# A change to a kernel

A Trainium2 kernel in raw Bass. Each change is traced through the code before it is run; then its result is given, and at the end why.

## The inputs

From the reference program:

~~~python
D_MODEL = 1024
BATCH = 1
SEQ = 256
DEPTH = 1
DEC_BATCH = 1
DEC_SEQ = 1024
PAST_LEN = 512
GRID_W = 64
D_CONV = 512
CONV_WIDTH = 31
N_HEADS_NA = 8
HEAD_DIM = 64
D_ATTN = N_HEADS_NA * HEAD_DIM
NA_ROWS_MAX = 8
NA_COLS = 16
N_EXPERTS = 16
D_EXPERT = 2048
EC_CAPACITY = 2
N_MOD = 6
EPS = 1e-6
D_IN = 2 * D_CONV + 3 * D_ATTN + 2 * D_MODEL
kernel_name = "hybrid_conformer_natten_ec_diffusion_step"
_drawn_inputs = setup_inputs
def setup_inputs(seed: int = 0) -> dict:
    key = jax.random.key(seed)
    ks = jax.random.split(key, 24)
    def nrm(k, shape, scale):
        return jax.random.normal(k, shape, jnp.float32) * scale
    L = DEPTH
    return {
        'x_prompt': nrm(ks[0], (BATCH, SEQ, D_MODEL), 1.0),
        'x_sample': nrm(ks[1], (DEC_BATCH, DEC_SEQ, D_MODEL), 1.0),
        'cache_ctx_k': nrm(ks[2], (DEC_BATCH, L, PAST_LEN, N_HEADS_NA, HEAD_DIM), 1.0),
        'cache_ctx_v': nrm(ks[3], (DEC_BATCH, L, PAST_LEN, N_HEADS_NA, HEAD_DIM), 1.0),
        'c': nrm(ks[4], (DEC_BATCH, D_MODEL), 1.0),
        'c_ctx': nrm(ks[5], (D_MODEL,), 1.0),
        'w_ada': nrm(ks[6], (L, D_MODEL, N_MOD * D_MODEL), 0.5 * D_MODEL ** -0.5),
        'b_ada': nrm(ks[7], (L, N_MOD * D_MODEL), 0.02),
        'norm1_g': 1.0 + nrm(ks[8], (L, D_MODEL), 0.02),
        'w_in': nrm(ks[9], (L, D_MODEL, D_IN), D_MODEL ** -0.5),
        'conv_dw_w': nrm(ks[10], (L, CONV_WIDTH, D_CONV), CONV_WIDTH ** -0.5),
        'conv_dw_b': nrm(ks[11], (L, D_CONV), 0.02),
        'conv_ln_g': 1.0 + nrm(ks[12], (L, D_CONV), 0.02),
        'conv_ln_b': nrm(ks[13], (L, D_CONV), 0.02),
        'w_conv_pw': nrm(ks[14], (L, D_CONV, D_MODEL), D_CONV ** -0.5),
        'na_rpb': nrm(ks[15], (L, N_HEADS_NA, 2 * NA_ROWS_MAX - 1, 2 * NA_COLS - 1), 0.1),
        'w_attn_o': nrm(ks[16], (L, D_ATTN, D_MODEL), D_ATTN ** -0.5),
        'w_out': nrm(ks[17], (L, D_MODEL, D_MODEL), D_MODEL ** -0.5),
        'norm2_g': 1.0 + nrm(ks[18], (L, D_MODEL), 0.02),
        'w_router': nrm(ks[19], (L, D_MODEL, N_EXPERTS), D_MODEL ** -0.5),
        'w_gate_e': nrm(ks[20], (L, N_EXPERTS, D_MODEL, D_EXPERT), D_MODEL ** -0.5),
        'w_up_e': nrm(ks[21], (L, N_EXPERTS, D_MODEL, D_EXPERT), D_MODEL ** -0.5),
        'w_down_e': nrm(ks[22], (L, N_EXPERTS, D_EXPERT, D_MODEL), D_EXPERT ** -0.5),
        'final_g': 1.0 + nrm(ks[23], (D_MODEL,), 0.02),
    }
def setup_inputs(seed=0):
    import zlib
    import numpy as np
    out = dict(_drawn_inputs(seed))
    spreads = {}
    factors = {'cache_ctx_k': 6.553,
     'cache_ctx_v': 5.582,
     'norm1_g': 3.104,
     'conv_dw_b': 8.0,
     'conv_ln_g': 8.0,
     'conv_ln_b': 8.0,
     'na_rpb': 174.183,
     'norm2_g': 7.209,
     'final_g': 23.729}
    for name, (base, spread) in spreads.items():
        noise = np.random.default_rng([zlib.crc32(name.encode()), seed]).standard_normal(out[name].shape)
        drawn = base * np.exp(spread * noise) if base else spread * noise
        out[name] = __import__('jax').numpy.asarray(drawn.astype(out[name].dtype))
    for name, factor in factors.items():
        out[name] = (out[name] * factor).astype(out[name].dtype)
    return out
~~~

## The kernel

This version passes the check below. Parts that the changes do not touch are left out, as marked.

~~~python
from contextlib import ExitStack
import numpy as np
import concourse.bass as bass
from concourse import mybir
ALU = mybir.AluOpType
ACT = mybir.ActivationFunctionType
F32 = mybir.dt.float32
F32R = mybir.dt.float32r
U32 = mybir.dt.uint32
AX_X = mybir.AxisListType.X
ds = bass.ds
P = 128
D = 1024
KD = D // P
TS, TP = 1024, 256
T = TS + TP
NT = T // P
GRID_W = 64
ROWS = TS // GRID_W
PAST = 512
DC = 512
KC = DC // P
TAPS = 31
PAD = TAPS // 2
DH = 64
HEADS = 8
# ... lines 27 to 32 left out
MASKED = -1e30
RPB_R, RPB_C = 15, 31
SLOTS = 14
# ... lines 36 to 40 left out
PAIRS = []
# ... lines 42 to 45 left out
def window_masks():
# ... lines 47 to 49 left out
    col = np.where((kc >= start) & (kc < start + 16), 0.0, MASKED).astype(np.float32)
# ... lines 51 to 54 left out
def backbone(nc, A, O):
    ctx = ExitStack()
    with ctx:
        def sem(name):
            return ctx.enter_context(nc.semaphore(name))
        arena_at = -(-nc.sbuf_base // 32) * 32
        arena = ctx.enter_context(nc.sbuf_tensor("arena", [P, 53120], F32))
        def at(off, *dims):
            n = int(np.prod(dims))
            v = arena[:, off:off + n]
            if len(dims) == 1:
                return v
            names = "abcd"[:len(dims)]
            return v.rearrange(f"p ({' '.join(names)}) -> p {' '.join(names)}",
                               **{k: d for k, d in zip(names, dims)})
        def rounded_at(name, off, *dims):
            v = nc.alloc_sbuf_tensor_at(name, [P, int(np.prod(dims))], F32R, offset=arena_at + 4 * off)
            return v[:, :].rearrange("p (a b) -> p a b", a=dims[0])
# ... lines 73 to 79 stand in the diff
        hT = at(HT, KD, T)
        conv = at(CONV, KC, CONV_W)
        glu = at(GLU, KC, GLU_W)
        qT = at(Q, KC, T)
        kT = at(K, KC, T)
        vtok = at(V, NT, DC)
        xin = at(K, NT, D)
        ws = [at(R + 2048 * i, KD, 256) for i in range(4)]
        sg = at(R + 8192, 2, 512)
        sq = [at(R + 7168, KC, 512), at(R + 2048, KC, 512)]
        rs = at(GLU + 2944, T)
        bias = [[(at(GLU + 2944 * i + 1472 * h, SLOTS, GRID_W), at(GLU + 2944 * i + 1472 * h + 896, 9, GRID_W))
# ... lines 92 to 101 stand in the diff
        wm = [at(R + 3072 * i, 24, P) for i in range(2)]
        w_up = [rounded_at(f"w_up{i}", R + 6144 + 2048 * i, 16, P) for i in range(2)]
        w_down = [rounded_at(f"w_down{i}", R + 3072 * i, 16, P) for i in range(2)]
# ... lines 105 to 144 left out
        C = R + 10240
        def const(*dims):
            nonlocal C
            v = at(C, *dims)
            C += int(np.prod(dims))
            return v
        ident, ones = const(P), const(P)
# ... lines 152 to 156 left out
        dw = const(KC, TAPS)
        wr = const(KD, NE)
        ss, std, rstd = const(NT), const(NT), const(NT)
        eps = const(1)
# ... lines 161 to 175 stand in the diff
        modrow = at(C + P + DC, 2, 256)
        braw = at(C, 2, SLOTS, GRID_W)
        mask = at(C + 2 * SLOTS * GRID_W, 10, GRID_W)
        gs = [at(GLU + 4096, 2, 512), at(C, 2, 512)]
# ... lines 180 to 193 left out
        rpbp = nc.dram_tensor("rpbp", (RP + NR + RP,), F32, kind="Internal")
        rpbp_ap = rpbp.ap()
        w_in = A["w_in"][0].rearrange("(k p) n -> p k n", p=P)
        w_ada = A["w_ada"][0].rearrange("(k p) n -> p k n", p=P)
# ... lines 198 to 207 left out
        ws_in = [sem(f"ws_in{i}") for i in range(4)]
        wm_in = [sem(f"wm_in{i}") for i in range(2)]
        slot_in = [sem(f"slot_in{i}") for i in range(6)]
        bias_in, b14_ok = sem("bias_in"), sem("b14_ok")
# ... lines 212 to 220 left out
        pads, u_ready, sg_ok, u_free, qk_free = (sem(n) for n in ("pads", "u_ready", "sg_ok", "u_free", "qk_free"))
        v_ready, v_done = sem("v_ready"), sem("v_done")
        chain = sem("chain")
        conv_done = sem("conv_done")
# ... lines 225 to 232 stand in the diff
        wh_ok, wl_ok, hh_ok, hl_ok = sem("wh_ok"), sem("wl_ok"), sem("hh_ok"), sem("hl_ok")
# ... lines 234 to 239 left out
        xhat_out, state_out, y_out = sem("xhat_out"), sem("state_out"), sem("y_out")
# ... lines 241 to 245 left out
        ht_ready, hhi_ok, hlo_ok = sem("ht_ready"), sem("hhi_ok"), sem("hlo_ok")
# ... lines 247 to 303 stand in the diff
        @block.sync
        def _(sp):
            def vec(name, row):
                n = int(np.prod(A[name].shape)) // P
                flat = A[name]
                while len(flat.shape) > 1:
                    flat = flat[0]
                sp.dma_start(rows[row:row + n, :], flat.rearrange("(k p) -> k p", p=P)).then_inc(rows_in, 16)
            for name, key in (("c", "c"), ("c_ctx", "ctx"), ("norm1_g", "n1"), ("norm2_g", "n2"), ("b_ada", "bada"),
                              ("conv_dw_b", "dwb"), ("conv_ln_g", "lng"), ("conv_ln_b", "lnb")):
                vec(name, CV[key])
            sp.dma_start(dwr[0:TAPS, :], A["conv_dw_w"][0]).then_inc(dwr_in, 16)
# ... lines 316 to 329 stand in the diff
            sp.dma_start(rpbp_ap[RP + NR:].rearrange("(a b) -> a b", a=1), eps_zero[0:1, 0:RP]).then_inc(rpb_done, 16)
            sp.dma_start(rpbp_ap[RP:RP + NR].rearrange("(a b) -> a b", a=HEADS),
                         A["na_rpb"][0].rearrange("h r c -> h (r c)")).then_inc(rpb_done, 16)
            for j in range(8):
# ... lines 334 to 336 left out
                n0 = 2 * DC * (j // 4) + P * (j % 4)
                ws_load(j % 2, w_in, n0, n0 + DC)
# ... lines 339 to 345 stand in the diff
            sp.wait_ge(dw_ok, 1)
            sp.wait_ge(colv_ok, 1)
            sp.dma_start(mask, A["window_masks"]).then_inc(mask_in, 16)
            def load_bias(hp):
                for h in range(2):
                    for half in range(2):
                        off = RP + (1 - half) * RPB_C + 15 - (GRID_W - 1)
                        src = bass.AP(rpbp, off + (2 * hp + h) * RPB_R * RPB_C,
                                      [[1, GRID_W], [RPB_C, SLOTS], [1, GRID_W]])
                        sp.dma_start(braw[64 * half:64 * half + 64, h, :, :], src).then_inc(bias_in, 16)
# ... lines 356 to 360 left out
            sp.dma_start(O["state_k"][0, 0].rearrange("(t p) h d -> p t (h d)", p=P), kst).then_inc(state_out, 16)
            sp.wait_ge(v_done, 20)
            sp.dma_start(O["state_v"][0, 0].rearrange("(t p) h d -> p t (h d)", p=P), vtok[:, 8:10, :]).then_inc(state_out, 16)
            sp.wait_ge(ln_var, 2)
            sp.dma_start(vc, A["cache_ctx_v"][0, 0].rearrange("(t p) h d -> p t (h d)", p=P)).then_inc(vc_in, 16)
# ... lines 366 to 380 stand in the diff
                with sp.Fori(0, 3) as i:
# ... lines 382 to 445 left out
        def _(pool):
            nc.gpsimd.memset(ident, 0.0).then_inc(idents, 1)
            nc.gpsimd.memset(ones, 1.0).then_inc(idents, 1)
# ... lines 449 to 451 left out
            nc.gpsimd.affine_select(out=ident, in_=ident, compare_op=ALU.not_equal, fill=1.0, base=0,
                                    pattern=[[-1, P]], channel_multiplier=1).then_inc(idents, 1)
# ... lines 454 to 492 stand in the diff
                    nc.gpsimd.indirect_dma_start(
                        out=xg[0:cap, i, :], out_offset=None, in_=xhat,
                        in_offset=bass.IndirectOffsetOnAxis(ap=gidx[0:cap, i:i + 1].bitcast(U32), axis=0)).then_inc(gathered, 16)
            def scatter(e):
                pool.wait_ge(ye_ok, e * 3 + 3)
                pool.wait_ge(sidx_ok, e + 1)
                pool.sem_inc(pool_turn, 1)
                nc.gpsimd.indirect_dma_start(
                    out=yacc, out_offset=bass.IndirectOffsetOnAxis(ap=sidx[:, 0:1].bitcast(U32), axis=0),
                    in_=ye, in_offset=None, compute_op=ALU.add).then_inc(scattered, 16)
                nc.gpsimd.indirect_dma_start(
                    out=yacc.rearrange("t (n c) -> (t n) c", n=4),
                    out_offset=bass.IndirectOffsetOnAxis(ap=sidx[:, 1:2].bitcast(U32), axis=0),
                    in_=yep, in_offset=None, compute_op=ALU.add).then_inc(scattered, 16)
# ... lines 507 to 514 left out
        def _(pe):
            def mm(out, lhsT, rhs, start, stop):
                return nc.tensor.matmul(out, lhsT, rhs, start=start, stop=stop)
            def tr(out, in_, n):
                return nc.tensor.transpose(out, in_, ident[0:n, 0:n])
# ... lines 520 to 600 left out
            for tc, (t0, n) in enumerate(TOK):
# ... lines 602 to 605 left out
                if tc < 2:
                    for h in (2 * tc, 2 * tc + 1):
                        if h < 2:
                            pe.wait_ge(ks_done, h + 1)
                        else:
                            pe.wait_ge(kc_done, h - 1)
                        for t in range(PAST // P):
                            last = tr(bank[6 + h % 2][:, P * t:P * t + P], kraw[:, t, P * h:P * h + P], P)
                        last.then_inc(kc_ready, 1)
            pe.wait_ge(kc_done, 4)
# ... lines 616 to 681 stand in the diff
                        pe.wait_ge(wm_in[s], i * 64 + (256 * tc + 64))
                        pe.wait_ge(m_free, i * 2 + (8 * tc + s + 1))
                        for which, k0, src, c0 in ((2, 16, conv, CONV_AT[tc]), (3, 20, qT, t0)):
# ... lines 685 to 855 left out
        def _(act):
# ... lines 857 to 936 left out
            for t in range(2):
                act.wait_ge(ks_ready, t + 1)
                A_(kst[:, t, :], bank[6 + t][:, :], ACT.Copy).then_inc(ks_done, 1)
# ... lines 940 to 948 left out
            for tc, (t0, n) in enumerate(TOK):
                c0 = CONV_AT[tc]
                for k in range(KC):
                    act.wait_ge(ln_norm, 4 * tc + k + 1)
                    last = A_(conv[:, k, c0:c0 + n], conv[:, k, c0:c0 + n], ACT.Silu, scale=colv[:, CV["lng"] + k:CV["lng"] + k + 1],
# ... lines 954 to 1002 stand in the diff
            def sigmoids(s, n, before):
                act.wait_ge(m_ready, before + 1)
# ... lines 1005 to 1012 stand in the diff
                    A_(h_up[q][:, :, 0:n], hT[:, 2 * q:2 * q + 2, t0:t0 + n], ACT.Copy).then_inc(hh_ok, 1)
# ... lines 1014 to 1082 left out
            def xe_leave(e, c0, c1):
                for c in range(c0, c1):
                    act.wait_ge(tin_ready, e * 16 + 8)
                    A_(xeT[:, c, :], bank[c // 4][:, P * (c % 4):P * (c % 4) + P], ACT.Identity,
                       bias=sh2[:, c, 0:1], scale=A2[:, c, 0:1]).then_inc(xe_act, 1)
# ... lines 1088 to 1149 left out
        def _(dve):
            V_ = nc.vector
            steps = [0]
# ... lines 1153 to 1218 left out
            base = steps[0]
# ... lines 1220 to 1231 left out
            for tc, (t0, n) in enumerate(TOK):
                c0 = CONV_AT[tc]
                dve.wait_ge(ln_sum, tc + 1)
                for k in range(KC):
                    V_.scalar_tensor_tensor(out=conv[:, k, c0:c0 + n], in0=bank[2 * tc][:, 0:n], scalar=-1.0 / DC,
                                            in1=conv[:, k, c0:c0 + n], op0=ALU.mult, op1=ALU.add).then_inc(ln_mid, 1)
            for tc, (t0, n) in enumerate(TOK):
# ... lines 1239 to 1243 left out
                for k in range(KC):
                    V_.tensor_tensor(conv[:, k, c0:c0 + n], conv[:, k, c0:c0 + n], rs[:, t0:t0 + n], ALU.mult).then_inc(ln_norm, 1)
            dve.wait_ge(ada_copied, 26)
# ... lines 1247 to 1313 stand in the diff
            def gated(s, t0, n, c, before):
# ... lines 1315 to 1317 left out
                last.then_inc(m_free, 1)
                dve.wait_ge(m_free, before + 3)
                V_.tensor_tensor(merged[:, ds(c, 1), t0:t0 + n].rearrange("p a n -> p (a n)"),
                                 gs[s][:, 0, 0:n], gs[s][:, 1, 0:n], ALU.add).then_inc(m_done, 1)
# ... lines 1322 to 1418 left out
            src = [affT[0:GP, 0:TS // 2], work[0:GP, :]]
# ... lines 1420 to 1548 left out
~~~

## The check

Each version is built for the chip and then run in the instruction-level simulator with its race detector on. The run must end, and the outputs must be finite and agree with the reference within bounds. A version can fail by a data race, a semaphore race, a deadlock, NaN or inf, wrong values, a read of memory that it has not written, or a refusal by the build. The simulator fills memory that was never written with NaN and refuses most reads of bytes that still belong to an earlier tile.

## Change 1, to the kernel above

~~~diff
--- before.py
+++ after.py
@@ -73,7 +73,8 @@
         def plain_at(name, off, *dims):
             v = nc.alloc_sbuf_tensor_at(name, [P, int(np.prod(dims))], F32, offset=arena_at + 4 * off)
             return v[:, :].rearrange("p (a b) -> p a b", a=dims[0])
-        bank = [ctx.enter_context(nc.psum_tensor(f"bank{i}", [P, 512], F32)) for i in range(8)]
+        psum = ctx.enter_context(nc.psum_tensor("bank", [P, 8 * 512], F32))
+        bank = [psum[:, 512 * i:512 * i + 512] for i in range(8)]
         HT, CONV, GLU = 0, 10240, 15480
         Q, K, V = 21400, 26520, 31640
         R = 36760
@@ -92,10 +93,8 @@
                  for h in range(2)] for i in range(2)]
         kcT = at(R, KC, PAST)
         vc = at(R + 2048, PAST // P, DC)
-        S = at(R + 4096, 2, 576)
-        Pr = at(R + 5248, 2, 1088)
-        PT = at(R + 7424, 2, 1152)
-        qz = at(R + 9728, 4, P)
+        PT = at(R + 4096, 2, 9 * P)
+        Ploc = [[at(R + 6400 + 1152 * i + 576 * h, 576) for h in range(2)] for i in range(2)]
         kraw = at(R + 4096, PAST // P, DC)
         kst = at(R + 6144, 2, DC)
         merged = at(K, KD, T)
@@ -161,15 +160,16 @@
         small = const(3, 16)
         marks = const(16)
         eps_zero = const(64)
-        otok = const(2, P)
-        mx, nmx, sums = const(2, 3), const(2), const(4, 2)
-        rsum, rinv = const(4), const(4)
+        mx, nmx, sums = const(2, 2, 2), const(2, 2), const(2, 2, 2)
+        rsum = const(2, 2)
+        rinv, over = const(2, P), const(2, P)
         lg, aff = const(NT, NE), const(NT, NE)
         gT, iT = const(2, NE), const(2, NE + 1)
         gidx, sidx = const(2), const(2)
         GP = 2 * 32 + NE
         vals, valsR, idxu = const(P), const(P), const(P)
         idxf, idxfR = const(P), const(P)
+        Pctx = [[at(R + 8704, PAST), at(R + 9216, PAST)], [at(R + 9728, PAST), at(C - 5 * P, PAST)]]
         half_off, quarter = const(1), const(1)
         iP = const(NE)
         rows, dwr = at(C, P), at(C + P, DC)
@@ -225,8 +225,8 @@
         kc_ready, kc_done, ks_ready, ks_done = sem("kc_ready"), sem("kc_done"), sem("ks_ready"), sem("ks_done")
         ln_sum, ln_mid, ln_sq, ln_var, ln_std, ln_norm, ln_done = (
             sem(n) for n in ("ln_sum", "ln_mid", "ln_sq", "ln_var", "ln_std", "ln_norm", "ln_done"))
-        bias_ok, qz_ok = sem("bias_ok"), sem("qz_ok")
-        s_ready, s_added, nmax_ok, p_ok = sem("s_ready"), sem("s_added"), sem("nmax_ok"), sem("p_ok")
+        bias_ok = sem("bias_ok")
+        s_loc, s_ctx, s_added, c_max, nmax_ok, p_ok = (sem(n) for n in ("s_loc", "s_ctx", "s_added", "c_max", "nmax_ok", "p_ok"))
         tg_ready, tg_act, tg_dve, o_done = sem("tg_ready"), sem("tg_act"), sem("tg_dve"), sem("o_done")
         m_ready, m_sig, m_done = sem("m_ready"), sem("m_sig"), sem("m_done")
         up6, down6 = sem("up6"), sem("down6")
@@ -247,57 +247,44 @@
         pr_ready, pv_ok, pt_ready, psil_ok, hp_ok = (sem(n) for n in ("pr_ready", "pv_ok", "pt_ready", "psil_ok", "hp_ok"))
         ye_ok, sidx_ok, scattered = sem("ye_ok"), sem("sidx_ok"), sem("scattered")
         sq8, std8, y_ok = sem("sq8"), sem("std8"), sem("y_ok")
-        pe_turn, pool_turn = sem("pe_turn"), sem("pool_turn")
-        m_free, vv_ready, s_part, sum_ok, rinv_ok = (sem(n) for n in ("m_free", "vv_ready", "s_part", "sum_ok", "rinv_ok"))
+        pool_turn = sem("pool_turn")
+        m_free, vv_ready, sum_ok, rinv_ok = (sem(n) for n in ("m_free", "vv_ready", "sum_ok", "rinv_ok"))
         rinv6, router = sem("rinv6"), sem("router")
-        UNITS = []
-        for i, (r0, nr, sl) in enumerate(PAIRS):
-            UNITS += [(i, r0 * GRID_W, nr, sl, hd) for hd in range(2)]
-        for i in range(TP // P):
-            UNITS += [(len(PAIRS) + i, TS, 0, 0, hd) for hd in range(2)]
-        NU = len(UNITS)
-        LOCAL_UNITS = 2 * len(PAIRS)
-        def blocks(u):
-            qt, tok, nr, _, _ = UNITS[u]
+        HP = HEADS // 2
+        TILES = [(i, r0 * GRID_W, nr, sl) for i, (r0, nr, sl) in enumerate(PAIRS)]
+        TILES += [(len(PAIRS) + i, TS, 0, 0) for i in range(TP // P)]
+        NTL = len(TILES)
+        NP = HP * NTL
+        LOC = [TILES[g % NTL][2] > 0 for g in range(NP)]
+        NLOC = sum(LOC)
+        LOC0 = [sum(LOC[:g]) for g in range(NP + 1)]
+        def groups(g):
+            nr = TILES[g % NTL][2]
             if nr == 0:
-                return [[(b * P, P, ("v", tok // P + b)) for b in range(TP // P)]]
-            g = [[(b * P, P, ("v", tok // P + b)) for b in range(4)],
-                 [(576 + b * P, P, ("c", b)) for b in range(4)]]
-            if nr == 9:
-                g.append([(512, GRID_W, ("v", tok // P + 4))])
-            return g
-        GROUPS = []
-        def order():
-            out = [("S", 0)]
-            for u in range(NU):
-                if u + 1 < NU:
-                    out.append(("S", u + 1))
-                if u >= 1:
-                    out.append(("V", u - 1))
-                out.append(("T", u))
-                if u >= 3 and u % 2:
-                    out.append(("O", (u - 3) // 2))
-            out += [("V", NU - 1), ("O", NU // 2 - 1)]
-            return out
-        ORDER = order()
-        for kind, n in ORDER:
-            if kind == "T":
-                GROUPS += [("P", n, g) for g in range(len(blocks(n)))]
-            if kind == "O":
-                GROUPS.append(("O", n, 0))
-        NG = len(GROUPS)
-        assert NG % 3 == 0, NG
-        BY_DVE = [k == "P" and g == 0 for k, _, g in GROUPS]
-        NG_DVE, NG_ACT = sum(BY_DVE), NG - sum(BY_DVE)
-        def group_done_at(eng, hh, par, i):
-            n = sum(x == BY_DVE[i] for x in BY_DVE[:i + 1])
-            if BY_DVE[i]:
-                eng.wait_ge(tg_dve, hh * (2 * NG_DVE) + (par * NG_DVE + n))
-            else:
-                eng.wait_ge(tg_act, hh * (2 * NG_ACT) + (par * NG_ACT + n))
-        def groups_before(eng, hh, par):
-            eng.wait_ge(tg_dve, hh * (2 * NG_DVE) + par * NG_DVE)
-            eng.wait_ge(tg_act, hh * (2 * NG_ACT) + par * NG_ACT)
+                return [("P", True), ("R", False)]
+            return [("LA", True), ("CA", False), ("LB", True), ("CB", True), ("R", False)]
+        GROUPS = [(g, kind, by_dve) for g in range(NP) for kind, by_dve in groups(g)]
+        GROUP_AT = {(g, kind): i for i, (g, kind, _) in enumerate(GROUPS)}
+        RING = []
+        for g in range(NP):
+            RING += [(g, kind) for kind, _ in groups(g)] + [(g, "O")]
+        RING_AT = {use: i for i, use in enumerate(RING)}
+        NG_DVE = sum(by_dve for _, _, by_dve in GROUPS)
+        NG_ACT = len(GROUPS) - NG_DVE
+        def ring_bank(use):
+            return bank[5 + RING_AT[use] % 3]
+        def group_done(eng, g, kind):
+            i = GROUP_AT[g, kind]
+            by_dve = GROUPS[i][2]
+            eng.wait_ge(tg_dve if by_dve else tg_act, sum(d == by_dve for _, _, d in GROUPS[:i + 1]))
+        def ring_free(eng, use):
+            i = RING_AT[use] - 3
+            if i >= 0:
+                g, kind = RING[i]
+                if kind == "O":
+                    eng.wait_ge(o_done, g + 1)
+                else:
+                    group_done(eng, g, kind)
         block = ctx.enter_context(nc.Block())
         def tile_groups():
             return [(c, tc) for tc in range(3) for c in range(KD)]
@@ -316,14 +303,17 @@
             def ws_load(s, src, n0, n1):
                 sp.dma_start(ws[s][:, :, 0:P], src[:, :, ds(n0, P)]).then_inc(ws_in[s], 16)
                 sp.dma_start(ws[s][:, :, P:2 * P], src[:, :, ds(n1, P)]).then_inc(ws_in[s], 16)
+            def ada_load(s, n0):
+                for k0 in range(0, KD, 4):
+                    sp.dma_start(ws[s][:, k0:k0 + 4, :], w_ada[:, k0:k0 + 4, ds(n0, 2 * P)]).then_inc(ws_in[s], 16)
             for s in range(4):
-                ws_load(s, w_ada, 256 * s, 256 * s + P)
+                ada_load(s, 256 * s)
                 if s < 3:
                     x_rows = A["x_sample"][0, 512 * s:512 * s + 512] if s < 2 else A["x_prompt"][0]
                     sp.dma_start(xin[:, 4 * s:min(4 * s + 4, NT), :], x_rows.rearrange("(t p) d -> p t d", p=P)).then_inc(x_in[s], 16)
             for s in range(4):
                 sp.wait_ge(ada_ready, s + 1)
-                ws_load(s, w_ada, 1024 + 256 * s, 1024 + 256 * s + P)
+                ada_load(s, 1024 + 256 * s)
             sp.dma_start(wr, A["w_router"][0].rearrange("(k p) n -> p k n", p=P)).then_inc(wr_in, 16)
             sp.wait_ge(rpb_zero, 1)
             sp.dma_start(rpbp_ap[0:RP].rearrange("(a b) -> a b", a=1), eps_zero[0:1, 0:RP]).then_inc(rpb_done, 16)
@@ -339,7 +329,7 @@
                 for a in range(2):
                     n = 8 + 2 * j + a
                     sp.wait_ge(ada_ready, n - 1)
-                    ws_load(2 + a, w_ada, 256 * n, 256 * n + P)
+                    ada_load(2 + a, 256 * n)
             for jj in range(2):
                 sp.wait_ge(u_ready, 6 * (7 + jj))
                 ws_load(jj, w_in, 2048 + 256 * jj, 2048 + 256 * jj + P)
@@ -366,15 +356,15 @@
             for hp in range(1, 4):
                 sp.wait_ge(b14_ok, 2 * hp)
                 load_bias(hp)
-            sp.wait_ge(o_done, 4 * NU // 2)
-            sp.wait_ge(tg_act, 4 * NG_ACT)
-            sp.wait_ge(tg_dve, 4 * NG_DVE)
+            sp.wait_ge(o_done, NP)
+            sp.wait_ge(tg_act, NG_ACT)
+            sp.wait_ge(tg_dve, NG_DVE)
             sp.wait_ge(state_out, 32)
             def wm_load(s, n0):
                 for k0, nk, src in ((0, 8, w_in[:, :, ds(n0 + 2560, P)]), (8, 8, w_in[:, :, ds(n0 + 3584, P)]),
                                     (16, 4, w_pw[:, :, ds(n0, P)]), (20, 4, w_ao[:, :, ds(n0, P)])):
                     sp.dma_start(wm[s][:, k0:k0 + nk, :], src).then_inc(wm_in[s], 16)
-            sp.wait_ge(vv_ready, 4 * NU)
+            sp.wait_ge(vv_ready, NP)
             wm_load(0, 0)
             wm_load(1, P)
             for tc in range(3):
@@ -454,39 +444,52 @@
             nc.gpsimd.memset(eps_zero[0:1, :], 0.0).then_inc(rpb_zero, 1)
             nc.gpsimd.memset(glu, 0.0).then_inc(pads, 1)
             pool.wait_ge(conv_done, 1)
-            nc.gpsimd.memset(qz, 0.0).then_inc(qz_ok, 1)
-            pool.wait_ge(qz_ok, 1)
-            pool.wait_ge(qk_free, 15)
             pool.wait_ge(mask_in, 16)
-            for hh in range(2):
-                for par in range(2):
-                    pool.wait_ge(bias_in, hh * 128 + (64 * par + 64))
-                    if hh == 0 and par == 1:
+            def bias_rows(hp, h):
+                m = mask[:, 0:1, :].to_broadcast((P, SLOTS, GRID_W))
+                nc.gpsimd.tensor_tensor(bias[hp % 2][h][0], braw[:, h, :, ::-1], m, ALU.add).then_inc(b14_ok, 1)
+            def bias_nine(hp, h):
+                b14, b9 = bias[hp % 2][h]
+                pool.wait_ge(b14_ok, 2 * hp + h + 1)
+                if h == 0:
+                    nc.gpsimd.tensor_tensor(b9, b14[:, 2:11, :], mask[:, 1:10, :], ALU.add).then_inc(bias_ok, 1)
+                else:
+                    nc.gpsimd.tensor_tensor(b9[:, 1:9, :], b14[:, 2:10, :], mask[:, 1:9, :], ALU.add).then_inc(bias_ok, 1)
+                    nc.gpsimd.tensor_tensor(b9[:, 0:1, :], b14[:, 10:11, :], mask[:, 9:10, :], ALU.add).then_inc(bias_ok, 1)
+            pool.wait_ge(bias_in, 64)
+            for h in range(2):
+                bias_rows(0, h)
+            for h in range(2):
+                bias_nine(0, h)
+            for g in range(NP):
+                hp, i = divmod(g, NTL)
+                pool.wait_ge(p_ok, 2 * g + 2)
+                if g >= 2:
+                    group_done(pool, g - 2, "R")
+                if LOC[g]:
+                    nc.gpsimd.tensor_tensor(rsum[:, g % 2, :], sums[:, g % 2, :, 0], sums[:, g % 2, :, 1], ALU.add).then_inc(sum_ok, 1)
+                else:
+                    nc.gpsimd.tensor_copy(rsum[:, g % 2, :], sums[:, g % 2, :, 1]).then_inc(sum_ok, 1)
+                pool.wait_ge(sum_ok, g + 1)
+                nc.gpsimd.tensor_tensor(rinv[:, g % 2, :].rearrange("p (a n) -> p a n", a=2), ones.rearrange("p (a n) -> p a n", a=2),
+                                        rsum[:, g % 2, :].unsqueeze(2).to_broadcast((P, 2, DH)), ALU.divide).then_inc(rinv_ok, 1)
+                if hp + 1 < HP and i == 1:
+                    pool.wait_ge(bias_in, 64 * hp + 128)
+                    if hp == 0:
                         pool.wait_ge(ln_norm, 12)
-                    pool.wait_ge(qz_ok, (2 * hh + par) * NU + 1)
-                    for h in range(2):
-                        m = mask[:, 0:1, :].to_broadcast((P, SLOTS, GRID_W))
-                        nc.gpsimd.tensor_tensor(bias[par][h][0], braw[:, h, :, ::-1], m, ALU.add).then_inc(b14_ok, 1)
-                    pool.wait_ge(b14_ok, hh * 4 + (2 * par + 2))
-                    for h in range(2):
-                        b14, b9 = bias[par][h]
-                        nc.gpsimd.tensor_tensor(b9, b14[:, 2:11, :], mask[:, 1:10, :], ALU.add).then_inc(bias_ok, 1)
-                    for u in range(NU):
-                        qt, _, _, _, hd = UNITS[u]
-                        if hh or par or u >= 4:
-                            pool.wait_ge(s_ready, (2 * hh + par) * NU + u - 3)
-                        if u == 0:
-                            pool.wait_ge(bias_ok, hh * 4 + (2 * par + 2))
-                        pool.wait_ge(qz_ok, (2 * hh + par) * NU + u + 1)
-                        half = slice(64 * hd, 64 * hd + 64)
-                        nc.gpsimd.tensor_copy(qz[half, u % 4, :],
-                                              qT[half, 2 * hh + par, qt * P:qt * P + P]).then_inc(qz_ok, 1)
+                    else:
+                        pool.wait_ge(s_added, 2 * LOC0[NTL * hp])
+                    bias_rows(hp + 1, 0)
+                if hp + 1 < HP and i == 2:
+                    bias_rows(hp + 1, 1)
+                if hp + 1 < HP and i in (3, 4):
+                    bias_nine(hp + 1, i - 3)
             pool.wait_ge(xhat_out, 16 * NT)
             for tc, (_, n) in enumerate(TOK):
                 pool.wait_ge(x1_out[tc], 16 * (n // P))
             def gather(e):
                 pool.wait_ge(gidx_ok, e + 1)
-                if not isinstance(e, int):
+                if e > 0:
                     pool.wait_ge(tin_ready, e * 16)
                 pool.sem_inc(pool_turn, 1)
                 for i, cap in enumerate((CAP_S, CAP_P)):
@@ -616,66 +619,90 @@
             pe.wait_ge(ln_mid, 12)
             pe.wait_ge(ln_std, 3)
             pe.wait_ge(vc_in, 16)
-            SL, SC, TB, OB = (0, 1), (2, 3), (4, 5, 6), 7
-            def head_pair(t, tile_of, hp):
-                return t[:, ds(hp, 1), tile_of].rearrange("p a n -> p (a n)")
-            with pe.Fori(0, 2) as hh:
-                for par in range(2):
-                    hp = hh * 2 + par
-                    su = hh * (2 * NU) + par * NU
-                    sl_ = hh * (2 * LOCAL_UNITS) + par * LOCAL_UNITS
-                    gcount = 0
-                    for kind, u in ORDER:
-                        qt, tok, nr, _, hd = UNITS[min(u, NU - 1)]
-                        if kind == "S":
-                            pe.wait_ge(qz_ok, su + (u + 2))
-                            if u >= 2:
-                                pe.wait_ge(p_ok, su + (u - 1))
-                            if nr:
-                                if u >= 1:
-                                    pe.wait_ge(s_added, sl_ + u)
-                                w = nr * GRID_W // 2
-                                for b in range(2):
-                                    mm(bank[SL[b]][:, 0:w], qz[:, u % 4, :], head_pair(kT, slice(tok + b * w, tok + b * w + w), hp), True, True)
-                                last = mm(bank[SC[u % 2]][:, 0:PAST], qz[:, u % 4, :], head_pair(kcT, slice(0, PAST), hp), True, True)
-                            else:
-                                last = mm(bank[SC[u % 2]][:, 0:TP], qz[:, u % 4, :], head_pair(kT, slice(TS, T), hp), True, True)
-                            last.then_inc(s_ready, 1)
-                        if kind == "T":
-                            pe.wait_ge(p_ok, su + (u + 1))
-                            for g in blocks(u):
-                                if gcount >= 3:
-                                    group_done_at(pe, hh, par, gcount - 3)
-                                elif gcount == 0 and par:
-                                    groups_before(pe, hh, par)
-                                if g[0][1] < P:
-                                    pe.sem_inc(pe_turn, 1)
-                                for b, (col, n, _) in enumerate(g):
-                                    last = tr(bank[TB[gcount % 3]][0:n, P * b:P * b + P], Pr[:, u % 2, col:col + n], P)
-                                last.then_inc(tg_ready, 1)
-                                gcount += 1
-                        if kind == "V":
-                            g0 = GROUPS.index(("P", u, 0))
-                            flat = [(i, b, blk) for i, g in enumerate(blocks(u)) for b, blk in enumerate(g)]
-                            if hd == 0:
-                                pe.wait_ge(o_done, hh * NU + (par * NU // 2 + u // 2))
-                            seen = -1
-                            for m, (i, b, (col, n, (src, st))) in enumerate(flat):
-                                if i != seen:
-                                    group_done_at(pe, hh, par, g0 + i)
-                                    seen = i
-                                vsrc = vc if src == "c" else vtok
-                                last = mm(bank[OB][:, DH * hd:DH * hd + DH], PT[0:n, u % 2, P * (4 * i + b):P * (4 * i + b) + P],
-                                          vsrc[0:n, st, ds(hp * P + DH * hd, DH)], m == 0, m == len(flat) - 1)
-                            last.then_inc(vv_ready, 1)
-                        if kind == "O":
-                            pe.wait_ge(o_done, hh * NU + (par * NU // 2 + u + 1))
-                            group_done_at(pe, hh, par, gcount - 3)
-                            tr(bank[TB[gcount % 3]][:, 0:P], otok[:, u % 2, :], P).then_inc(tg_ready, 1)
-                            gcount += 1
-                groups_before(pe, hh, 2)
-            pe.wait_ge(tg_act, 4 * NG_ACT)
-            pe.wait_ge(tg_dve, 4 * NG_DVE)
+            HALF = (slice(0, DH), slice(DH, P))
+            def scores_local(g):
+                hp = g // NTL
+                qt, tok, nr, _ = TILES[g % NTL]
+                if LOC0[g]:
+                    pe.wait_ge(s_added, 2 * LOC0[g])
+                q = [qT[HALF[h], hp, P * qt:P * qt + P] for h in range(2)]
+                k = [kT[HALF[h], hp, tok:tok + nr * GRID_W] for h in range(2)]
+                if nr == 9:
+                    mm(bank[1][:, 0:64], q[0], k[0][:, 512:576], True, True)
+                last = mm(bank[2][:, :], q[1], k[1][:, 0:512], True, True)
+                last = mm(bank[0][:, :], q[0], k[0][:, 0:512], True, True)
+                if nr == 9:
+                    last = mm(bank[1][:, 448:512], q[1], k[1][:, 512:576], True, True)
+                last.then_inc(s_loc, 1)
+            def scores_context(g):
+                hp = g // NTL
+                qt, tok, nr, _ = TILES[g % NTL]
+                if g:
+                    pe.wait_ge(p_ok, 2 * g)
+                for h in range(2):
+                    keys = kcT[HALF[h], hp, :] if nr else kT[HALF[h], hp, TS:T]
+                    last = mm(bank[3 + h][:, 0:PAST if nr else TP], qT[HALF[h], hp, P * qt:P * qt + P], keys, True, True)
+                last.then_inc(s_ctx, 1)
+            def turn_weights(g):
+                nr = TILES[g % NTL][2]
+                for kind, _ in groups(g):
+                    h = 1 if kind[1:] == "B" or kind == "P" else 0
+                    pe.wait_ge(p_ok, 2 * g + (2 if kind in ("R", "P") else h + 1))
+                    ring_free(pe, (g, kind))
+                    out = ring_bank((g, kind))
+                    if kind == "P":
+                        for h in range(2):
+                            for b in range(2):
+                                last = tr(out[:, 256 * h + P * b:256 * h + P * b + P], Pctx[g % 2][h][:, P * b:P * b + P], P)
+                    elif kind == "R":
+                        if nr == 9:
+                            tr(out[0:64, 0:P], Ploc[g % 2][0][:, 512:576], P)
+                            tr(out[0:64, P:2 * P], Ploc[g % 2][1][:, 0:64], P)
+                        pe.wait_ge(rinv_ok, g + 1)
+                        last = mm(out[:, 2 * P:3 * P],
+                                  rinv[:, g % 2, :], ident, True, True)
+                    else:
+                        src = Pctx[g % 2][h]
+                        if kind[0] == "L":
+                            src = Ploc[g % 2][h][:, 64:576] if nr == 9 and h else Ploc[g % 2][h][:, 0:512]
+                        for b in range(4):
+                            last = tr(out[:, P * b:P * b + P], src[:, P * b:P * b + P], P)
+                    last.then_inc(tg_ready, 1)
+            def weigh(g):
+                hp = g // NTL
+                qt, tok, nr, _ = TILES[g % NTL]
+                ring_free(pe, (g, "O"))
+                out = ring_bank((g, "O"))
+                if nr:
+                    parts = [(b, vtok, tok // P + b) for b in range(4)] + [(4 + b, vc, b) for b in range(4)]
+                    if nr == 9:
+                        parts.append((8, vtok, tok // P + 4))
+                else:
+                    parts = [(b, vtok, tok // P + b) for b in range(2)]
+                    group_done(pe, g, "P")
+                for m, (b, src, t) in enumerate(parts):
+                    for h in range(2):
+                        if nr and b in (0, 4):
+                            group_done(pe, g, "LC"[b // 4] + "AB"[h])
+                        if b == 8 and h == 0:
+                            group_done(pe, g, "R")
+                        last = mm(out[HALF[h], 0:P], src[:, t, P * hp + DH * h:P * hp + DH * h + DH], PT[:, h, P * b:P * b + P],
+                           m == 0, m == len(parts) - 1)
+                last.then_inc(vv_ready, 1)
+            scores_local(0)
+            scores_context(0)
+            for g in range(NP + 1):
+                if g:
+                    turn_weights(g - 1)
+                if g + 1 < NP and LOC[g + 1]:
+                    scores_local(g + 1)
+                if g:
+                    weigh(g - 1)
+                if g + 1 < NP:
+                    scores_context(g + 1)
+            pe.wait_ge(o_done, NP)
+            pe.wait_ge(tg_act, NG_ACT)
+            pe.wait_ge(tg_dve, NG_DVE)
             for tc, (t0, n) in enumerate(TOK):
                 with pe.Fori(0, 4) as i:
                     for s in range(2):
@@ -954,49 +981,37 @@
                               bias=colv[:, CV["lnb"] + k:CV["lnb"] + k + 1])
                 last.then_inc(ln_done, 1)
             act.wait_ge(state_out, 32)
-            SC, TB = (2, 3), (4, 5, 6)
-            plan = []
-            for kind, n in ORDER:
-                if kind == "S" and n >= 0:
-                    plan.append(("E", n))
-                if kind == "T":
-                    plan += [("G", GROUPS.index(("P", n, g))) for g in range(len(blocks(n)))]
-                if kind == "O":
-                    plan.append(("G", GROUPS.index(("O", n, 0))))
-            with act.Fori(0, 2) as hh:
-                for par in range(2):
-                    hp = hh * 2 + par
-                    su = hh * (2 * NU) + par * NU
-                    for kind, n in plan:
-                        if kind == "E":
-                            u = n
-                            nr = UNITS[u][2]
-                            act.wait_ge(nmax_ok, su + (u + 1))
-                            gprev = GROUPS.index(("P", u - 2, len(blocks(u - 2)) - 1)) + 1 if u >= 2 else 0
-                            if u >= 4:
-                                act.wait_ge(sum_ok, su + (u - 3))
-                            if u >= 2:
-                                act.wait_ge(tg_ready, hh * (2 * NG) + (par * NG + gprev))
-                            if nr:
-                                act.wait_ge(s_added, hh * (2 * LOCAL_UNITS) + (par * LOCAL_UNITS + u + 1))
-                                A_(Pr[:, u % 2, 0:nr * GRID_W], S[:, u % 2, 0:nr * GRID_W], ACT.Exp, bias=nmx[:, u % 2:u % 2 + 1],
-                                   accum_out=sums[:, u % 4, 0:1])
-                                A_(Pr[:, u % 2, 576:576 + PAST], bank[SC[u % 2]][:, 0:PAST], ACT.Exp, bias=nmx[:, u % 2:u % 2 + 1],
-                                   accum_out=sums[:, u % 4, 1:2]).then_inc(p_ok, 1)
-                            else:
-                                A_(Pr[:, u % 2, 0:TP], bank[SC[u % 2]][:, 0:TP], ACT.Exp, bias=nmx[:, u % 2:u % 2 + 1],
-                                   accum_out=sums[:, u % 4, 1:2]).then_inc(p_ok, 1)
-                        elif not BY_DVE[n]:
-                            what, m, g = GROUPS[n]
-                            act.wait_ge(tg_ready, hh * (2 * NG) + (par * NG + n + 1))
-                            src = bank[TB[n % 3]]
-                            if what == "O":
-                                A_(qT[:, ds(hp, 1), P * m:P * m + P].rearrange("p a n -> p (a n)"), src[:, 0:P], ACT.Copy).then_inc(tg_act, 1)
-                            else:
-                                if m >= 2:
-                                    act.wait_ge(vv_ready, su + (m - 1))
-                                blk = blocks(m)[g]
-                                A_(PT[0:blk[0][1], m % 2, 512 * g:512 * g + P * len(blk)], src[0:blk[0][1], 0:P * len(blk)], ACT.Copy).then_inc(tg_act, 1)
+            def exponentials(g):
+                act.wait_ge(nmax_ok, g + 1)
+                if g >= 2:
+                    act.wait_ge(sum_ok, g - 1)
+                nr = TILES[g % NTL][2]
+                for h in range(2):
+                    m = nmx[:, g % 2, h:h + 1]
+                    if nr:
+                        A_(Ploc[g % 2][h][:, 0:64 * nr], Ploc[g % 2][h][:, 0:64 * nr], ACT.Exp, bias=m, accum_out=sums[:, g % 2, h, 0:1])
+                    n = PAST if nr else TP
+                    A_(Pctx[g % 2][h][:, 0:n], bank[3 + h][:, 0:n], ACT.Exp, bias=m, accum_out=sums[:, g % 2, h, 1:2]).then_inc(p_ok, 1)
+            def leave_ring(g, kind):
+                act.wait_ge(tg_ready, GROUP_AT[g, kind] + 1)
+                src = ring_bank((g, kind))
+                if kind == "R":
+                    if TILES[g % NTL][2] == 9:
+                        A_(PT[0:64, :, 8 * P:9 * P], src[0:64, 0:2 * P].rearrange("p (a n) -> p a n", a=2), ACT.Copy)
+                    if g >= 2:
+                        act.wait_ge(o_done, g - 1)
+                    A_(over[:, g % 2, :], src[:, 2 * P:3 * P], ACT.Copy).then_inc(tg_act, 1)
+                else:
+                    h, o = int(kind[1] == "B"), 512 if kind[0] == "C" else 0
+                    A_(PT[:, h, o:o + 512], src, ACT.Copy).then_inc(tg_act, 1)
+            for g in range(NP + 1):
+                mine = [kind for kind, by_dve in groups(g - 1) if not by_dve] if g else []
+                for kind in mine[0:1]:
+                    leave_ring(g - 1, kind)
+                if g < NP:
+                    exponentials(g)
+                for kind in mine[1:]:
+                    leave_ring(g - 1, kind)
             def weight_hi(s, loads):
                 act.wait_ge(wm_in[s], loads)
                 A_(w_up[s], wm[s][:, 0:16, :], ACT.Copy).then_inc(wh_ok, 1)
@@ -1005,8 +1020,9 @@
                 act.wait_ge(m_done, before + 1)
                 for g in range(2):
                     A_(gs[s][:, g, 0:n], bank[4 * s + g][:, 0:n], ACT.Sigmoid).then_inc(m_sig, 1)
-            act.wait_ge(s_added, 4 * LOCAL_UNITS)
-            act.wait_ge(tg_act, 4 * NG_ACT)
+            act.wait_ge(s_added, 2 * NLOC)
+            act.wait_ge(tg_act, NG_ACT)
+            act.wait_ge(vv_ready, NP)
             def h_hi(tc):
                 t0, n = TOK[tc]
                 for q in range(KD // 2):
@@ -1247,67 +1263,55 @@
             link(V_.tensor_tensor(mod[:, 16:48, :], modraw[:, 16:48, :], bcast(CV["bada"] + 16, 32), ALU.add))
             link(V_.scalar_tensor_tensor(out=A2, in0=sc2, scalar=1.0, in1=bcast(CV["n2"], KD), op0=ALU.add, op1=ALU.mult))
             V_.memset(marks[:, 5:6], 0.0).then_inc(mod2_ok, 1)
-            SL, SC, TB, OB = (0, 1), (2, 3), (4, 5, 6), 7
-            plan = []
-            for kind, n in ORDER:
-                if kind == "S":
-                    plan.append(("M", n))
-                if kind == "T":
-                    plan.append(("G", GROUPS.index(("P", n, 0))))
-                if kind == "V":
-                    plan.append(("D", n))
-            base = steps[0]
-            with dve.Fori(0, 2) as hh:
-                for par in range(2):
-                    hp = hh * 2 + par
-                    su = hh * (2 * NU) + par * NU
-                    link_n = [base]
-                    dve.wait_ge(bias_ok, hh * 4 + (2 * par + 2))
-                    for kind, n in plan:
-                        if kind == "M":
-                            u = n
-                            _, _, nr, sl, hd = UNITS[u]
-                            dve.wait_ge(s_ready, su + (u + 1))
-                            if u >= 2:
-                                dve.wait_ge(p_ok, su + (u - 1))
-                            sc_bank = bank[SC[u % 2]]
-                            if nr:
-                                w = nr * GRID_W // 2
-                                V_.tensor_reduce(mx[:, u % 2, 2:3], sc_bank[:, 0:PAST], AX_X, ALU.max).then_inc(s_part, 1)
-                                for b in range(2):
-                                    bt = bias[par][hd][0][:, sl - 1:sl - 1 + nr, :] if nr == 8 else bias[par][hd][1]
-                                    bt = bt.rearrange("p a n -> p (a n)")[:, b * w:b * w + w]
-                                    V_.tensor_tensor_reduce(S[:, u % 2, b * w:b * w + w], bank[SL[b]][:, 0:w], bt, 1.0, MASKED,
-                                                            ALU.add, ALU.max, mx[:, u % 2, b:b + 1]).then_inc(s_added if b else s_part, 1)
-                                dve.wait_ge(s_added, hh * (2 * LOCAL_UNITS) + (par * LOCAL_UNITS + u + 1))
-                                V_.tensor_reduce(nmx[:, u % 2:u % 2 + 1], mx[:, u % 2, 0:3], AX_X, ALU.max, negate=True).then_inc(nmax_ok, 1)
-                            else:
-                                V_.tensor_reduce(nmx[:, u % 2:u % 2 + 1], sc_bank[:, 0:TP], AX_X, ALU.max, negate=True).then_inc(nmax_ok, 1)
-                        if kind == "G":
-                            what, m, g = GROUPS[n]
-                            dve.wait_ge(tg_ready, hh * (2 * NG) + (par * NG + n + 1))
-                            if m >= 2:
-                                dve.wait_ge(vv_ready, su + (m - 1))
-                            blk = blocks(m)[0]
-                            V_.tensor_copy(PT[:, m % 2, 0:P * len(blk)], bank[TB[n % 3]][:, 0:P * len(blk)]).then_inc(tg_dve, 1)
-                            dve.wait_ge(p_ok, su + (m + 1))
-                            if UNITS[m][2]:
-                                V_.tensor_tensor(rsum[:, m % 4:m % 4 + 1], sums[:, m % 4, 0:1], sums[:, m % 4, 1:2], ALU.add).then_inc(sum_ok, 1)
-                            else:
-                                V_.tensor_copy(rsum[:, m % 4:m % 4 + 1], sums[:, m % 4, 1:2]).then_inc(sum_ok, 1)
-                            dve.wait_ge(sum_ok, su + (m + 1))
-                            V_.reciprocal(rinv[:, m % 4:m % 4 + 1], rsum[:, m % 4:m % 4 + 1]).then_inc(rinv_ok, 1)
-                        if kind == "D" and n % 2:
-                            m = n // 2
-                            dve.wait_ge(vv_ready, su + (n + 1))
-                            dve.wait_ge(rinv_ok, su + (n + 1))
-                            if m >= 2:
-                                dve.wait_ge(tg_ready, hh * (2 * NG) + (par * NG + GROUPS.index(("O", m - 2, 0)) + 1))
-                            for hd in range(2):
-                                u = n - 1 + hd
-                                last = V_.tensor_scalar(otok[:, m % 2, DH * hd:DH * hd + DH], bank[OB][:, DH * hd:DH * hd + DH],
-                                                        rinv[:, u % 4:u % 4 + 1], None, ALU.mult)
-                            last.then_inc(o_done, 1)
+            dve.wait_ge(state_out, 32)
+            dve.wait_ge(kc_done, 4)
+            V_.memset(PT[64:P, :, 8 * P:9 * P], 0.0)
+            def add_bias(g):
+                hp = g // NTL
+                qt, tok, nr, sl = TILES[g % NTL]
+                if g % NTL == 0:
+                    dve.wait_ge(bias_ok, 3 * hp + 3)
+                dve.wait_ge(s_loc, LOC0[g] + 1)
+                for h in range(2):
+                    b14, b9 = bias[hp % 2][h]
+                    bt = (b14[:, sl - 1:sl - 1 + nr, :] if nr == 8 else b9).rearrange("p a n -> p (a n)")
+                    src = psum[:, 0:64 * nr] if h == 0 else psum[:, 3 * 512 - 64 * nr:3 * 512]
+                    V_.tensor_tensor_reduce(Ploc[g % 2][h][:, 0:64 * nr], src, bt, 1.0, MASKED, ALU.add, ALU.max,
+                                            mx[:, g % 2, h, 0:1]).then_inc(s_added, 1)
+            def context_max(g, h):
+                n = PAST if TILES[g % NTL][2] else TP
+                V_.tensor_reduce(mx[:, g % 2, h, 1:2], bank[3 + h][:, 0:n], AX_X, ALU.max).then_inc(c_max, 1)
+            def leave_ring(g, kind):
+                dve.wait_ge(tg_ready, GROUP_AT[g, kind] + 1)
+                src = ring_bank((g, kind))
+                if kind == "P":
+                    V_.tensor_copy(PT[:, :, 0:256], src.rearrange("p (a n) -> p a n", a=2)).then_inc(tg_dve, 1)
+                else:
+                    h, o = int(kind[1] == "B"), 512 if kind[0] == "C" else 0
+                    V_.tensor_copy(PT[:, h, o:o + 512], src).then_inc(tg_dve, 1)
+            add_bias(0)
+            for g in range(NP + 1):
+                mine = [kind for kind, by_dve in groups(g - 1) if by_dve] if g else []
+                if g < NP:
+                    dve.wait_ge(s_ctx, g + 1)
+                    context_max(g, 0)
+                for kind in mine[0:1]:
+                    leave_ring(g - 1, kind)
+                if g < NP:
+                    context_max(g, 1)
+                    dve.wait_ge(c_max, 2 * g + 2)
+                    mine_at = slice(0, 2) if LOC[g] else slice(1, 2)
+                    V_.tensor_reduce(nmx[:, g % 2, :], mx[:, g % 2, :, mine_at], AX_X, ALU.max, negate=True).then_inc(nmax_ok, 1)
+                for kind in mine[1:]:
+                    leave_ring(g - 1, kind)
+                if g + 1 < NP and LOC[g + 1]:
+                    add_bias(g + 1)
+                if g:
+                    qt = TILES[(g - 1) % NTL][0]
+                    dve.wait_ge(vv_ready, g)
+                    out = ring_bank((g - 1, "O"))
+                    group_done(dve, g - 1, "R")
+                    V_.tensor_tensor(qT[:, (g - 1) // NTL, P * qt:P * qt + P], out[:, 0:P], over[:, (g - 1) % 2, :], ALU.mult).then_inc(o_done, 1)
             def weight_lo(s, tiles):
                 dve.wait_ge(wh_ok, tiles)
                 V_.tensor_tensor(w_down[s], wm[s][:, 0:16, :], w_up[s].bitcast(F32), ALU.subtract).then_inc(wl_ok, 1)
~~~

### Trace

1. Hunks in order.
- `psum` becomes one [128, 4096] tensor and `bank[i]` a 512-column slice.
- `S`, `Pr`, `qz` go. `PT` is at R+4096..6400, `Ploc` at R+6400..8704, `Pctx` at R+8704..10240 plus `at(C - 5 * P, PAST)`.
- Constants: `otok` goes; `rinv` and `over` are 256 floats each.
- Semaphores: `s_loc`, `s_ctx`, `c_max` arrive; `s_ready`, `s_part`, `qz_ok`, `pe_turn` leave.
- Schedule tables: `TILES`, `GROUPS`, and a `RING` over banks 5, 6, 7.
- SP: `ada_load` and new final waits. Pool: bias building, `rsum`, `rinv`, and the `gather` condition.
- PE, ACT and DVE attention loops are rewritten. ACT gains a `vv_ready` wait.

2. PSUM: 4096 floats are 16 KiB per partition, the whole memory, and each slice is one 2 KiB bank. Every matmul output stays within one bank. The DVE read `psum[:, 0:576]` spans banks 0 and 1; the Trainium skill (Advanced Engine Details) says trn2 can read several banks in one instruction.

3. Space: the constants lose 256+6+2+8+4+4=280 floats and gain 8+4+8+4+256+256=536, a growth of 1 KiB. The total depends on constants left out, so it cannot be formed.

4. Does `Pctx[1][1]` hit something live? `C - 5 * P` is taken just after `vals, valsR, idxu, idxf, idxfR`, so it covers the first four, 512 floats. They are named for the router, which follows attention; any early write to them would stand in lines left out. Later DVE writes follow its wait for `vv_ready` NP, which PE raises after all transposes. The other three `Pctx` regions end at R+10240, exactly where constants begin.

5. `ada_load` makes two DMAs of four k-blocks by 256 columns. The old pair made two of eight by 128. Same bytes, same 32 increments.

6. Aliases at entry. The memset of `PT[64:P, :, 8 * P:9 * P]` touches R+5120..5248 (`kraw`) and R+6272..6400 (`kst`). `dve.wait_ge(kc_done, 4)` and `dve.wait_ge(state_out, 32)` close both. `Ploc` overlaps `sq[0]`, whose last sums precede `ln_std` and the DVE normalisation.

7. The removed `qz_ok` waits also carried Pool's `qk_free` 15. Can PE now read unfinished `qT` or `kT`? Those come out of PSUM, so ACT or DVE wrote them, during the projection. PE still waits `ln_mid` 12 from DVE and `ln_std` 3, later work on those in-order queues. The evacuation lines are left out, but both possible writers sit before a printed wait.

8. Local scores, nr=9. Head 0 puts keys 0:512 in bank 0 and 512:576 in bank 1 columns 0:64, contiguous in `psum`. Head 1 puts keys 512:576 at bank 1 columns 448:512 and 0:512 in bank 2; DVE reads 960..1536, so row 8 comes first. `b9[:, 0:1]` takes `b14[:, 10:11]` with mask 9, and `b9[:, 1:9]` takes rows 2:10: the same rotation. Transposes use 0:64 for the tail and 64:576 for the blocks. Values agree.

9. Bank 1 is written from row tiles 0 and 64; the PSUM page warns that different row tiles may not write one bank at once. Issue order is bank 1 (row 0), bank 2 (row 64), bank 0 (row 0), bank 1 (row 64). The last follows a 512-column matmul in its own row group, and matmuls complete in program order, so the 64-column first one is finished. Each start clears bits only, not data. Context heads use separate banks 3 and 4.

10. Buffer reuse at loop g. PE runs `turn_weights(g-1)`, `scores_local(g+1)`, `weigh(g-1)`, `scores_context(g+1)`.
- `Ploc[(g+1)%2]`: DVE waits `s_loc`, raised after `turn_weights(g-1)`.
- `Pctx[g%2]`: ACT waits `nmax_ok` g+1, behind `s_ctx` g+1, behind `turn_weights(g-2)`.
- Single `PT`: the copies of tile g wait its `tg_ready`, issued after `weigh(g-1)`; PE completes in order.
- Banks 0..2 use `s_added`, 3 and 4 use `p_ok` 2g.
- `sums`: `sum_ok` g-1. `over`: `o_done` g-1. `rinv`: `group_done(pool, g - 2, "R")`.

11. Is the two-part maximum ordered? `nmx` reads `mx` after `c_max` 2g+2; the bias reductions were issued earlier on the same FIFO. Non-local tiles slice 1:2 and ignore slot 0.

12. First trips for a deadlock. Scores 0 give `s_loc` 1, `s_ctx` 1; DVE adds bias, gives `nmax_ok` 1; ACT gives `p_ok` 2; Pool gives `rinv_ok` 1. PE scores tile 1. In turn 0, LA, CA, LB take banks 5, 6, 7; CB needs LA, taken by DVE after `context_max(1,0)`; R needs CA, taken by ACT before its exponentials. `weigh(0)` needs LB and CB; ACT reaches R after `nmax_ok` 2, which DVE raises before LB. DVE then waits `s_loc` 3, issued before that weigh. No cycle.

13. Middle: tile 8 of a head pair has P, R, O. P waits CB of tile 7, R waits R, O waits O. ACT did R(7) after exponentials(8), before R(8). Last: tile 39 is non-local; g=40 only turns and weighs, with every guard against a tile 40. Final counts NP=40, NG_ACT and NG_DVE match.

14. Bias: each pair gives `b14_ok` 2 and `bias_ok` 3; DVE waits 3hp+3. Pool waits `bias_in` 64hp+128 at i=1, and SP loads after `b14_ok` 2hp. Overwriting a buffer waits `ln_norm` 12 or `s_added` of all previous pairs.

15. Output: `rinv` as stationary against `ident` gives [64h+d, query], matching `out[HALF[h], 0:P]`. The halves accumulate in separate quadrants, so their starts do not disturb each other. Block 8 multiplies the upper rows by the memset zeros and finite `vtok`. The final product has one PSUM input. Overwriting `qT` follows its scores.

16. `gather` now tests `e > 0`. Its callers are left out; for an integer it skips only the first wait, and for a loop value the truth of the comparison is not shown. Pool's divide is SBUF only; the Trainium skill does not say whether that operation is accepted.

17. End: `wm_load` waits `vv_ready` NP, `w_up` waits ACT's `vv_ready` NP, covering PT, `Ploc` and `Pctx`.

18. No fault follows from the printed lines. The riskiest new access is the single `PT` refilled for each tile, closed by `tg_ready` coming behind `weigh(g-1)`. Residual doubt sits in `e > 0` and the Pool divide. The forecast is a pass.

Verdict before the run: it passes the check (chance of passing: 77 in 100).

### Result

The version was refused by the build.

~~~text
AssertionError: tensor_tensor on nc.gpsimd: divide with in0 dt.float32, in1 dt.float32 and out dt.float32 has no Pool-engine datapath: with a floating-point out the Pool engine runs only pow, or add, subtract and mult on floating-point inputs (neuron-cc: NCC_IBIR766 "the Pool engine only supports pow/add/subtract/mult for float TensorTensor", or NCC_IXCG966 / NCC_IXCG083 when in0 is a 32- or 64-bit integer); use nc.vector.tensor_tensor
  line 1550, in kernel: backbone(nc, ins, outs)
  line 435, in backbone: @block.gpsimd
  line 474, in _: nc.gpsimd.tensor_tensor(rinv[:, g % 2, :].rearrange("p (a n) -> p a n", a=2), ones.rearrange("p (a n) -> p a n", a=2),
~~~

## Trying a fix

The message refuses one instruction: `nc.gpsimd.tensor_tensor` with `ALU.divide`, both inputs and the output float32. For a `tensor_tensor` with a floating-point output Pool runs only pow, or add, subtract and mult on floating-point inputs. Change 1 added that divide as `ones` over `rsum`, broadcast to 64 columns per head; the kernel before used `V_.reciprocal` on DVE. Steps 16 and 18 left the divide only as a doubt. The other printed Pool arithmetic is adds and a copy, so nothing else needs mending. A repair must still supply a 128-column `rinv` and one `rinv_ok` per tile before the "R" matmul. DVE can do this from `rsum` after `sum_ok`, placed after `nmax_ok` and before it waits `vv_ready`, which depends on "R".

~~~diff
--- before.py
+++ after.py
@@ -472,6 +472,4 @@
                     nc.gpsimd.tensor_copy(rsum[:, g % 2, :], sums[:, g % 2, :, 1]).then_inc(sum_ok, 1)
                 pool.wait_ge(sum_ok, g + 1)
-                nc.gpsimd.tensor_tensor(rinv[:, g % 2, :].rearrange("p (a n) -> p a n", a=2), ones.rearrange("p (a n) -> p a n", a=2),
-                                        rsum[:, g % 2, :].unsqueeze(2).to_broadcast((P, 2, DH)), ALU.divide).then_inc(rinv_ok, 1)
                 if hp + 1 < HP and i == 1:
                     pool.wait_ge(bias_in, 64 * hp + 128)
@@ -1303,4 +1301,8 @@
                     mine_at = slice(0, 2) if LOC[g] else slice(1, 2)
                     V_.tensor_reduce(nmx[:, g % 2, :], mx[:, g % 2, :, mine_at], AX_X, ALU.max, negate=True).then_inc(nmax_ok, 1)
+                if g:
+                    dve.wait_ge(sum_ok, g)
+                    V_.reciprocal(rinv[:, (g - 1) % 2, :].rearrange("p (a n) -> p a n", a=2),
+                                  rsum[:, (g - 1) % 2, :].unsqueeze(2).to_broadcast((P, 2, DH))).then_inc(rinv_ok, 1)
                 for kind in mine[1:]:
                     leave_ring(g - 1, kind)
~~~

DVE now makes all 40 `rinv_ok` increments. For tile g-1 it waits `sum_ok` g, which needs only exponentials(g-1) and the "R" copy of tile g-3, both earlier, so no cycle forms. That "R" copy also guards reuse of `rsum` and `rinv`. Pool keeps its `sum_ok` wait, and no space changes. New risk lies in a reciprocal over a broadcast input. `gather` with `e > 0` was not yet reached by the build and may fail next. Chance of passing: 75 in 100.

The patched version failed with a data race.

~~~text
PsumBankConflict: PSUM bank conflict (core 0): PE WRITE(bank) and the earlier PE WRITE(bank) both use PSUM bank 1, partitions 0-31, and nothing orders them: the earlier instruction is PE instruction #943 and engine PE is only synchronized with PE instructions through #933. PSUM collision: two Tensor Engine matmuls from different row tiles (stationary operands at SBUF partitions 0 and 64, tiling mode 64x128) write the same PSUM bank quadrant (partitions 0-127 and 0-127) without ordering. The PE array runs different row tiles of one tiling mode concurrently; on trn2 this is NRT error 1004 (PSUM_COLLISION) at 4 or more fp32 columns per matmul and silently wrong sums at 1-2 columns. Order the two with a semaphore wait, or put them on different banks. (neuron-cc's scheduler fences such pairs, in a pass concourse does not run; Tile serializes the accesses to each PSUM bank.)
[cut]
~~~

### A second try, on top of the first

The first fault is gone: the build accepts the kernel. The data race now shown was hidden behind it. Step 9 met this pair but rested on queue order. In `scores_local`, a nine-row tile writes `bank[1][:, 0:64]` from `q[0]`, at partition 0, and `bank[1][:, 448:512]` from `q[1]`, at partition 64. Disjoint columns and two matmuls in between do not order different row tiles. The earlier write is #943, while PE is synchronised only through #933. The message is cut after its advice. Moving a tail to another bank would break the contiguous `psum` read, so a semaphore wait or an explicit drain is to separate the writes. Between tiles `s_added` already orders bank 1, and context heads keep banks 3 and 4. The removed `pe_turn` can carry the count.

~~~diff
--- before.py
+++ after.py
@@ -248,5 +248,5 @@
         ye_ok, sidx_ok, scattered = sem("ye_ok"), sem("sidx_ok"), sem("scattered")
         sq8, std8, y_ok = sem("sq8"), sem("std8"), sem("y_ok")
-        pool_turn = sem("pool_turn")
+        pe_turn, pool_turn = sem("pe_turn"), sem("pool_turn")
         m_free, vv_ready, sum_ok, rinv_ok = (sem(n) for n in ("m_free", "vv_ready", "sum_ok", "rinv_ok"))
         rinv6, router = sem("rinv6"), sem("router")
@@ -627,8 +627,9 @@
                 k = [kT[HALF[h], hp, tok:tok + nr * GRID_W] for h in range(2)]
                 if nr == 9:
-                    mm(bank[1][:, 0:64], q[0], k[0][:, 512:576], True, True)
+                    mm(bank[1][:, 0:64], q[0], k[0][:, 512:576], True, True).then_inc(pe_turn, 1)
                 last = mm(bank[2][:, :], q[1], k[1][:, 0:512], True, True)
                 last = mm(bank[0][:, :], q[0], k[0][:, 0:512], True, True)
                 if nr == 9:
+                    pe.wait_ge(pe_turn, sum(TILES[x % NTL][2] == 9 for x in range(g + 1)))
                     last = mm(bank[1][:, 448:512], q[1], k[1][:, 512:576], True, True)
                 last.then_inc(s_loc, 1)
~~~

The first tail matmul now signals its completion, and the second waits for exactly as many signals as nine-row tiles issued so far. Each signal comes from an earlier PE instruction, so no deadlock arises. One semaphore returns, giving the count of the kernel before change 1. The race stopped the run early in attention, so later faults could still show: another PSUM pairing in the ring banks, or `e > 0` in `gather`, although the build now accepts that. Chance of passing: 77 in 100.

The patched version passed the check.

The run confirms both repairs together; it was in the simulator, not on a chip. The patch cures both faults: DVE makes the reciprocal, and a semaphore separates the two row tiles. It gives up the division on Pool and any overlap of the tail matmuls. The first try's "needs only exponentials(g-1)" is false: `sum_ok` also stands behind Pool's bias work for earlier tiles and its waits.

## Why change 1 failed

Two rules decide the case. The build's own message gives the first: the Pool engine has a short list of operations for a floating-point output, and divide is not on it. It is a matter of operation and dtype alone, so no order of events could save the line. Before the change the inverse was taken on the Vector engine, and in its attention loop Pool only copied and added.

The second fault showed once the build passed. Two TensorE matmuls of one tiling mode from different row tiles must not write one PSUM bank quadrant unless a semaphore wait or something equal to it stands between them. Queue order and completion in program order do not keep the later one from starting while the earlier one runs, and disjoint columns do not help.

Before the change both heads used `qz` over all 128 partitions, zeroed outside the head's half. Every score matmul was then on the same rows of the array. Slicing `qT` and `kT` by `HALF[h]` split the heads over two row tiles, and the nine-row layout put both tails in one bank.

On a chip. The build refuses this version, so no program exists and nothing reaches a chip.

The trace in hindsight. Step 16 reached the right instruction and left it open. Checking that the divide was "SBUF only" did not check the operation, and step 18 then forecast a pass at 77, treating the open point as a small doubt.

The printed diff gave a reason to weigh it more. The removed line was `V_.reciprocal(rinv[:, m % 4:m % 4 + 1], ...)` on the Vector engine, and every other `nc.gpsimd.tensor_tensor` printed uses `ALU.add`. The divide was a new operation on a new engine, with nothing in the printed passing code to vouch for it.

Step 9 named the second hazard and then set it aside. It argued from the length of the matmul in between and from completion in program order. That is an argument about timing, and it puts no wait between the two writes, so its conclusion that the first one "is finished" was unsupported. The patched version adds that wait. Step 18's "No fault follows from the printed lines" is false, since both tail matmuls and their operands are printed, and the single `PT` it called the riskiest access is in neither fault. Steps 3, 4, 12 and 13 have no bearing on either fault.

To carry over. When a change moves arithmetic from the Vector engine to Pool, check the operation together with its dtypes, as well as the memory space. By this message, a Pool `tensor_tensor` with floating-point output accepts only pow, or add, subtract and mult on floating-point inputs, so a float divide is refused. When a change splits matmuls over row tiles, look for two row tiles of one tiling mode that write one PSUM bank quadrant; put them in different banks or put a semaphore wait or an explicit drain between their writes, because queue order is not enough.
